# A change to a kernel

A Trainium2 kernel in raw Bass. Each change is traced through the code before it is run; then its result is given, and at the end why.

## The inputs

From the reference program:

~~~python
D_MODEL = 1024
BATCH = 1
SEQ = 1024
DEPTH = 1
MLA_HEADS = 8
MLA_NOPE = 64
MLA_ROPE = 32
MLA_V = 64
MLA_QK = MLA_NOPE + MLA_ROPE
MLA_Q_RANK = 256
MLA_KV_RANK = 128
RET_HEADS = 4
RET_DK = 64
RET_DV = 128
CHUNK = 128
Q_BLOCK = 128
D_FF = 4 * D_MODEL
ROPE_BASE = 10000.0
EPS = 1e-5
MLA_WIDTH = MLA_HEADS * MLA_V
RET_WIDTH = RET_HEADS * RET_DV
MIX_WIDTH = MLA_WIDTH + RET_WIDTH
ALPHA = (2.0 * DEPTH) ** 0.25
BETA = (8.0 * DEPTH) ** -0.25
IN_SPLITS = (MLA_Q_RANK, MLA_KV_RANK, MLA_ROPE,
             RET_HEADS * RET_DK, RET_HEADS * RET_DK, RET_WIDTH, RET_WIDTH)
IN_WIDTH = sum(IN_SPLITS)
IN_OFFSETS = tuple(int(v) for v in np.cumsum(IN_SPLITS)[:-1])
DEPTH_2 = 2
GRID_W = 64
CTX_LEN = 256
EPS_2 = 1e-6
A_WIDTH = D_MODEL // 2
A_CONV_W = 31
B_GROUPS = 4
B_WIDTH = D_MODEL // 2
B_GROUP_DIM = B_WIDTH // B_GROUPS
C_WIDTH = D_MODEL // 2
C_CONV_W = 3
HEAD_DIM = 64
N_Q_HEADS = (D_MODEL // 2) // HEAD_DIM
N_KV_HEADS = max(N_Q_HEADS // 4, 1)
WINDOW = 128
def setup_inputs(seed=0):
    out = dict(first_inputs(seed))
    for name, value in second_inputs(seed + 1).items():
        if name != "x":
            out[name + "_2"] = value
    return out
def setup_inputs(seed=0):
    import zlib
    import numpy as np
    out = dict(_drawn_inputs(seed))
    spreads = {}
    factors = {'ln_in_b': 2.671,
     'b_ada': 5.873,
     'mla_q_norm': 8.0,
     'w_uq': 7.744,
     'mla_kv_norm': 8.0,
     'ret_gn_g': 8.0,
     'ret_gn_b': 8.0,
     'ln1_b': 2.723,
     'ln2_b': 2.805,
     'ctx_2': 44.679,
     'c_ctx_2': 3.06,
     'e_norm_2': 8.0,
     'e_b_mod_2': 5.225,
     'e_a_conv_b_2': 8.0,
     'e_a_ln_g_2': 8.0,
     'e_a_ln_b_2': 8.0,
     'e_a_pw_b_2': 8.0,
     'o_norm_2': 7.707,
     'o_b_mod_2': 3.638,
     'o_sink_2': 8.0,
     'final_norm_2': 24.638}
    for name, (base, spread) in spreads.items():
        noise = np.random.default_rng([zlib.crc32(name.encode()), seed]).standard_normal(out[name].shape)
        drawn = base * np.exp(spread * noise) if base else spread * noise
        out[name] = __import__('jax').numpy.asarray(drawn.astype(out[name].dtype))
    for name, factor in factors.items():
        out[name] = (out[name] * factor).astype(out[name].dtype)
    return out
~~~

## The kernel

This version passes the check below. Parts that the changes do not touch are left out, as marked.

~~~python
from contextlib import ExitStack
import concourse.bass as bass
import numpy as np
from concourse import mybir
F32 = mybir.dt.float32
F32R = mybir.dt.float32r
BF16 = mybir.dt.bfloat16
I32 = mybir.dt.int32
ALU = mybir.AluOpType
ACT = mybir.ActivationFunctionType
AX = mybir.AxisListType
P = 128
D = 1024
KT = D // P
# ... lines 15 to 109 left out
def build_program(nc, A, out):
    ctx = ExitStack()
    with ctx:
# ... lines 113 to 117 left out
        def S(name):
            mine = named.setdefault(current[0], {})
            if name not in mine:
                mine[name] = banks_of_signals[current[0] % 2][len(mine)]
            return mine[name]
# ... lines 123 to 129 left out
        RAW = [at(f"RAW{s}", [P, KT, P], F32, 32 * kb + 4 * kb * s) for s in range(2)]
        WH = [at(f"WH{s}", [P, KT, P], F32R, 40 * kb + 4 * kb * s) for s in range(2)]
        WL = [at(f"WL{s}", [P, KT, P], F32R, 48 * kb + 4 * kb * s) for s in range(2)]
# ... lines 133 to 173 left out
        raw_used = [whole(f"raw_used{s}") for s in range(2)]
        w_split = [whole(f"w_split{s}") for s in range(2)]
# ... lines 176 to 178 left out
        w_high = whole("w_high")
# ... lines 180 to 192 left out
        def stage(name, progs, raw=None, units=0, dmas=(), per_unit=1):
            n_raw = sum(2 * n for n, _ in raw or [])
            stages.append(dict(name=name, progs=progs, raw=raw or [], r0=count["raw"], u0=count["unit"],
# ... lines 196 to 199 left out
        def info(name):
            return next(s for s in stages if s["name"] == name)
        def cols(w, c0):
            return lambda s, i: w[:, bass.ds(c0 + i * 256 + s * P, P)].rearrange("(k p) n -> p k n", p=P)
        def load_unit(sp, r2, s, src, view):
            need(sp, raw_used[s], r2)
            sp.dma_start(view, src).then_inc(raw_loaded[s], 16)
        def split_unit(pool, s, r2, u2):
            pool.wait_ge(raw_loaded[s], r2 * 16 + 16)
            need(pool, unit_done[s], u2)
            pool.sem_inc(split_begun, 1)
            pool.tensor_scalar(WH[s][:], RAW[s][:], 1.0, 0.0, ALU.mult, ALU.add).then_inc(w_high, 1)
            pool.wait_ge(w_high, u2 * 2 + s + 1)
            need(pool, w_split[s], u2)
            pool.tensor_tensor(WL[s][:], RAW[s][:], WH[s][:].bitcast(F32), ALU.subtract).then_inc(w_split[s], 1)
            pool.wait_ge(w_split[s], u2 + 1)
            pool.sem_inc(raw_used[s], 1)
        def split_one(pool, r, U, k):
            raw, hi, lo = RAW[r % 2][:, 0:k, :], WH[U % 2][:, 0:k, :], WL[U % 2][:, 0:k, :]
            pool.wait_ge(raw_loaded[r % 2], (r // 2) * 16 + 16)
            need(pool, unit_done[U % 2], U // 2)
            pool.tensor_scalar(hi, raw, 1.0, 0.0, ALU.mult, ALU.add).then_inc(w_high, 1)
            pool.wait_ge(w_high, U + 1)
            need(pool, w_split[U % 2], U // 2)
            pool.tensor_tensor(lo, raw, hi.bitcast(F32), ALU.subtract).then_inc(w_split[U % 2], 1)
            pool.wait_ge(w_split[U % 2], U // 2 + 1)
            pool.sem_inc(raw_used[r % 2], 1)
        def split_pairs(pool, r0, u0, n_pairs, per_unit):
            turns(pool, n_pairs, lambda i: [split_unit(pool, s, i * per_unit + r0 // 2, i + u0 // 2)
                                            for s in range(2)])
        def gemm_unit(pe, s, u2, T, acts, order=range(KT), ready=None, side=None):
# ... lines 231 to 233 left out
            pe.wait_ge(w_split[s], u2 + 1)
            need(pe, unit_freed[s], u2)
            for j, k in enumerate(order):
                if ready and k in ready:
                    pe.wait_ge(*ready[k])
                for part, i in ((WH, 0), (WH, 1), (WL, 0)):
                    first, last = j == 0 and part is WH and i == 0, j == KT - 1 and part is WL
# ... lines 241 to 245 left out
            if side and not ready:
                for k in range(KT):
                    for part, i in ((WH, 0), (WH, 1), (WL, 0)):
                        m = pe.matmul(M[s][:, 0:CTX], part[s][:, k, :], side[i][:, k, :],
                                      start=k == 0 and part is WH and i == 0, stop=k == KT - 1 and part is WL)
            m.then_inc(unit_done[s], 1)
        def lead_in(name, T, signal, tiles=range(KT), freed=None, side=None):
            def first_unit(pe):
# ... lines 254 to 256 left out
                gemm_unit(pe, 0, info(name)["u0"] // 2, T, (HH, HL),
                          [k for k in range(KT) if k not in ready] + list(tiles), ready, side)
            return first_unit
        def gemm_pairs(pe, u0, n_pairs, T, acts, led=False, side=None):
# ... lines 261 to 279 left out
        class Modulation:
# ... lines 281 to 293 left out
            def rows(self, dve, q):
# ... lines 295 to 309 left out
                dve.sem_inc(vec_used[g % 2], 1)
# ... lines 311 to 345 left out
        def start_sp(sp, r0):
# ... lines 347 to 352 left out
        def start_dve(dve):
            dve.memset(ONES[:], 1.0).then_inc(S("ones"), 1)
            dve.wait_ge(moved, info("start")["dma_end"])
# ... lines 356 to 370 left out
            for t in range(0, NT, 2):
                dve.tensor_scalar(XT[:, t, :], XT[:, t, :], MV[:, t, 0:1], RS[:, t:t + 1], ALU.subtract,
# ... lines 373 to 381 left out
            dve.sem_inc(ada_added, 1)
# ... lines 383 to 394 left out
            def low(f):
                dve.wait_ge(S("li_hi"), f + 1)
                dve.tensor_tensor(HL[:, f, :], T32L[f % 4][:], HH[:, f, :].bitcast(F32), ALU.subtract)\
                   .then_inc(S("li_lo"), 1)
            t32(0)
            for f in range(0, KT, 2):
                if f + 2 < KT:
                    t32(f + 2)
                low(f)
                low(f + 1)
            dve.wait_ge(S("li_lo"), KT)
            dve.sem_inc(ada_added, 1)
        def start_act(act):
            act.wait_ge(moved, info("start")["dma_end"])
# ... lines 409 to 501 left out
        def angles(dve, q, half):
# ... lines 503 to 505 left out
            def step(ins):
# ... lines 507 to 509 left out
            step(dve.tensor_copy(TURN[:], POSI[:, c]))
            step(dve.tensor_scalar(ang[:, c], TURN[:], vec(inv), None, ALU.mult))
            step(dve.tensor_scalar(TURN[:], ang[:, c], 1.0 / (2.0 * np.pi), MAGIC, ALU.mult, ALU.add))
            step(dve.tensor_scalar(TURN[:], TURN[:], -MAGIC, None, ALU.add))
            for part in TWO_PI_PARTS:
                step(dve.scalar_tensor_tensor(out=ang[:, c], in0=TURN[:], scalar=-part, in1=ang[:, c], op0=ALU.mult,
                                              op1=ALU.add))
            step(dve.tensor_scalar(ang[:, c], ang[:, c], PI_SAFE, -PI_SAFE, ALU.min, ALU.max))
# ... lines 518 to 536 left out
        def win_dve(dve):
            u0 = info("win")["u0"]
# ... lines 539 to 564 left out
        def win_act(act):
            u0 = info("win")["u0"]
# ... lines 567 to 588 left out
        def win_pe(pe):
            u0 = info("win")["u0"]
# ... lines 591 to 607 left out
        def win_sp(sp, r0):
            for j in range(4):
                load_unit(sp, (r0 + j) // 2, j % 2, win_unit(j), RAW[j % 2][:])
# ... lines 611 to 613 left out
            for j in range(16):
                if 2 <= j < 10:
                    sp.dma_start(SPILL[:, j - 2, :], X[:, j - 2, :]).then_inc(x_spilled, 16)
                if j >= 4:
                    load_unit(sp, (r0 + j) // 2, j % 2, win_unit(j), RAW[j % 2][:])
# ... lines 619 to 622 left out
        def win_pool(pool):
            r0, u0 = info("win")["r0"], info("win")["u0"]
            for j in range(16):
                if j < 2:
                    pool.wait_ge(ada_added, j + 1)
                split_one(pool, r0 + j, u0 + j, KT)
# ... lines 629 to 673 left out
        def rpre_dve(dve):
# ... lines 675 to 679 left out
            dve.wait_ge(moved, info("rpre")["dma_end"])
# ... lines 681 to 730 left out
        def ret_dve(dve):
# ... lines 732 to 767 left out
            for h in range(RET_HEADS):
                for c in range(NT):
                    o = VT[:, c, h * P:(h + 1) * P]
                    q = 4 * c + h
                    dve.tensor_scalar(o, o, MV[:, q, 0:1], RS[:, q:q + 1], ALU.subtract, ALU.mult)\
# ... lines 773 to 777 left out
            for h in range(RET_HEADS):
# ... lines 779 to 781 left out
                dve.tensor_tensor(HL[:, 4 + h, :], RG[:, h, :], HH[:, 4 + h, :].bitcast(F32),
                                  ALU.subtract).then_inc(S("ret_lo"), 1)
# ... lines 784 to 824 left out
        def ret_pool(pool):
            pool.wait_ge(moved, info("ret")["dma_end"])
# ... lines 827 to 846 left out
            for n, ((hi, lo), src) in enumerate(parts):
                pool.wait_ge(mla_split, n + 2)
                pool.tensor_tensor(lo, src, hi.bitcast(F32), ALU.subtract).then_inc(mla_split, 1)
# ... lines 850 to 853 left out
        causal, before = MASKS[:, P:2 * P], MASKS[:, 2 * P:3 * P]
# ... lines 855 to 902 left out
        def spread(pe, j):
            take(pe)
            if j == 0:
                pe.wait_ge(moved, info("mla")["dma_end"])
# ... lines 907 to 1034 left out
        def rope_rows(pe, h, high):
            j = h // 2
            if j == 0:
                pe.wait_ge(*((S("ml_rope_first"), 32) if high else (S("ml_rope_in0"), 32)))
# ... lines 1039 to 1042 left out
        def mla_act(act):
            def high(tiles, j, src, done):
# ... lines 1045 to 1047 left out
            def q_high(j):
                act.wait_ge(*((S("ml_qp"), j) if j else (mla_lead, 1)))
                high(QHT, j, M[1] if j else G[0], S("ml_qhi"))
            def k_high(j):
                act.wait_ge(*((S("ml_kp"), j) if j else (mla_lead, 2)))
                high(KHT, j, M[1] if j else G[1], S("ml_khi"))
            def v_high(j):
# ... lines 1055 to 1062 left out
                act.sem_inc(S("ml_free"), 1)
# ... lines 1064 to 1066 left out
            def put_row(h, c):
# ... lines 1068 to 1071 left out
                act.sem_inc(S("ml_free"), 1)
            def chunk(h, c):
# ... lines 1074 to 1097 left out
                act.sem_inc(S("ml_num"), 1)
# ... lines 1099 to 1140 left out
        def mla_dve(dve):
            def low(tiles, highs, j, src, ready, done):
                for odd in range(2):
                    b = (2 * j + odd) % 4
                    dve.wait_ge(ready, 2 * j + odd + 1)
                    dve.tensor_tensor(tiles[b][0:NOPE, :], src[64 * odd:64 * odd + 64, :],
                                      highs[b][0:NOPE, :].bitcast(F32), ALU.subtract).then_inc(done, 1)
                if j:
                    dve.wait_ge(done, 2 * j + 2)
                    dve.sem_inc(S("ml_free"), 1)
            def q_low(j):
                low(QLT, QHT, j, M[1] if j else G[0], S("ml_qhi"), S("ml_qlo"))
            def k_low(j):
                low(KLT, KHT, j, M[1] if j else G[1], S("ml_khi"), S("ml_klo"))
            def rope_plain(r):
# ... lines 1156 to 1159 left out
                if r:
                    dve.wait_ge(S("ml_rot"), 3 * r + 1)
                    dve.sem_inc(S("ml_free"), 1)
            def rope_swapped(r):
# ... lines 1164 to 1166 left out
                dve.sem_inc(S("ml_free"), 1)
                dve.tensor_tensor(QROT[:], QROT[:], QTMP[:], ALU.add).then_inc(S("ml_rot"), 1)
            def rope_low(r):
                dve.wait_ge(S("ml_qrh"), r + 1)
                dve.tensor_tensor(QR[r][1][:], QROT[:], QR[r][0][:].bitcast(F32), ALU.subtract).then_inc(S("ml_qr"), 1)
# ... lines 1172 to 1182 left out
            def normal(j):
# ... lines 1184 to 1186 left out
                dve.sem_inc(S("ml_free"), 1)
            def out_low(j):
                dve.wait_ge(S("ml_outh"), j + 1)
                dve.tensor_tensor(HL[:, j, :], NUM[j][:], HH[:, j, :].bitcast(F32), ALU.subtract).then_inc(S("ml_out"), 1)
# ... lines 1191 to 1227 left out
        def mla_pool(pool):
            r = slice(NOPE, MLA_QK)
            pool.wait_ge(mla_split, N_SPLIT)
            for b in range(4):
# ... lines 1232 to 1235 left out
                pool.tensor_tensor(KLT[b][r, :], KR[r, :], KHT[b][r, :].bitcast(F32), ALU.subtract).then_inc(S("ml_kr"), 1)
# ... lines 1237 to 1267 left out
        def out_part(pe, f, ks, ready=None):
            U, s = info("oout")["u0"] + f, f % 2
            if ks[0] == 0:
                pe.wait_ge(w_split[s], U // 2 + 1)
                need(pe, unit_freed[s], U // 2)
            for k in ks:
                if ready and k >= 4:
                    pe.wait_ge(S(ready), k - 3)
                for part, moving in ((WH, HH), (WH, HL), (WL, HH)):
                    for n in range(2):
                        m = pe.matmul(G[s][:, 512 * n:512 * n + 512], part[s][:, k, :],
                                      moving[:, k, 512 * n:512 * n + 512], start=(k == 0 and part is WH and moving is HH),
                                      stop=(k == KT - 1 and part is WL))
            if ks[-1] == KT - 1:
                m.then_inc(unit_done[s], 1)
        def turn_stage(tag, att, tile0, gate, tmp):
# ... lines 1284 to 1296 left out
            def dve_(dve):
# ... lines 1298 to 1303 left out
                def low(j):
                    dve.wait_ge(S(tag + "_hi"), j + 1)
                    dve.tensor_tensor(HL[:, tile0 + j, :], tmp[j % 2][:], HH[:, tile0 + j, :].bitcast(F32),
                                      ALU.subtract).then_inc(S(tag + "_lo"), 1)
                gated(0)
                gated(1)
                for j in range(2, 4):
                    low(j - 2)
                    gated(j)
                low(2)
                low(3)
# ... lines 1315 to 1323 left out
        def out_stage(name, w, X_, gate, led):
# ... lines 1325 to 1333 left out
            def dve_(dve):
                u0 = info(name)["u0"]
# ... lines 1336 to 1348 left out
            def act_(act):
                u0 = info(name)["u0"]
# ... lines 1351 to 1356 left out
            def pe_(pe):
                for i in range(1, 4):
                    for s in range(2):
                        gemm_unit(pe, s, i + info(name)["u0"] // 2, SEQ, (HH, HL))
# ... lines 1361 to 1424 left out
        def wf_U(i):
            return info("wf")["u0"] + i
# ... lines 1427 to 1429 left out
        def wf_sp(sp, r0):
            for i, (kind, c, f, n) in enumerate(WF):
                r = r0 + i
# ... lines 1433 to 1435 left out
                load_unit(sp, r // 2, r % 2, src.rearrange("(k p) n -> p k n", p=P),
                          RAW[r % 2][:, 0:4 if kind == "b" else 8, :])
# ... lines 1438 to 1446 left out
        def wf_pool(pool):
            r0 = info("wf")["r0"]
            pool.wait_ge(mla_values, N_PAIR)
            for i, (kind, c, f, n) in enumerate(WF):
                split_one(pool, r0 + i, wf_U(i), 4 if kind == "b" else 8)
        def wf_unit(pe, i):
            kind, c, f, n = WF[i]
            U, s = wf_U(i), wf_U(i) % 2
            if kind == "o":
                need(pe, unit_freed[s], U // 2 - 1)
                if i in (2, 3):
                    pe.wait_ge(w_high, U + 1)
                    for part, moving in ((WH, HH), (WH, HL), (WL, HH)):
                        if part is WL:
                            pe.wait_ge(w_split[s], U // 2 + 1)
                        for k in range(KT):
                            m = pe.matmul(G[s][:, wf_bank(i)], part[s][:, k, :], moving[:, k, half(n)],
                                          start=(k == 0 and part is WH and moving is HH), stop=(k == KT - 1 and part is WL))
                    m.then_inc(unit_done[s], 1)
                    return
                pe.wait_ge(w_split[s], U // 2 + 1)
            else:
                pe.wait_ge(w_split[s], U // 2 + 1)
# ... lines 1470 to 1475 left out
            for j, k in enumerate(order):
# ... lines 1477 to 1481 left out
                for part, moving in ((WH, hi), (WH, lo), (WL, hi)):
                    for h in ((0, 1) if n == 2 else (n,)):
                        m = pe.matmul(G[s][:, wf_bank(i) if kind == "o" else half(h)], part[s][:, k, :], moving[:, half(h)],
                                      start=(j == 0 and part is WH and moving is hi),
                                      stop=(j == len(order) - 1 and part is WL))
            m.then_inc(unit_done[s], 1)
        def wf_lead(pe):
            def products(s, k):
                for part, moving in ((WH, HH), (WH, HL), (WL, HH)):
                    m = pe.matmul(G[s][:, half(0)], part[s][:, k, :], moving[:, k, half(0)],
                                  start=(k == 4 and part is WH and moving is HH), stop=(k == 3 and part is WL))
                return m
            for s in range(2):
                pe.wait_ge(w_split[s], wf_U(s) // 2 + 1)
# ... lines 1496 to 1679 left out
        def wf_dve(dve):
            def freed(u):
                U = wf_U(WF_AT[u])
# ... lines 1683 to 1702 left out
            def feed_low(u):
# ... lines 1704 to 1706 left out
                dve.tensor_tensor(FLT[k][:, cc], T2[a % 2][:, cc], FHT[k][:, cc].bitcast(F32), ALU.subtract)\
# ... lines 1708 to 1735 left out
            def low(f, h):
                dve.wait_ge(S("l1_hi"), KT * h + f + 1)
                dve.tensor_tensor(HL[:, f, half(h)], HT[f % 2][:], HH[:, f, half(h)].bitcast(F32), ALU.subtract)\
# ... lines 1739 to 1763 left out
            for f in range(1, KT):
                scaled("l1", f, 0)
                low(f - 1, 0)
# ... lines 1767 to 1769 left out
            low(KT - 1, 0)
# ... lines 1771 to 1779 left out
            for f in range(1, KT):
                scaled("l1", f, 1)
                low(f - 1, 1)
                evict_ff(("b", 0, f - 1, 0))
            low(KT - 1, 1)
# ... lines 1785 to 1794 left out
            def en_low(f, h):
                dve.wait_ge(S("en_hi"), KT * h + f + 1)
                dve.tensor_tensor(HL[:, f, half(h)], ET[f % 2][:], HH[:, f, half(h)].bitcast(F32), ALU.subtract)\
# ... lines 1798 to 1814 left out
            def context_low():
                for i in range(2):
                    dve.wait_ge(S("cx_hi"), i + 1)
                    dve.tensor_tensor(HLC[:, 4 * i:4 * i + 4, :], TCX[i][:], HHC[:, 4 * i:4 * i + 4, :].bitcast(F32),
                                      ALU.subtract).then_inc(S("cx_lo"), 1)
# ... lines 1820 to 1865 left out
                rms_add(f - 1, 1)
                if f + 2 < KT:
                    en_scaled(f + 2, 0)
                if f + 1 < KT:
                    en_low(f + 1, 0)
            rms_add(KT - 1, 1)
            en_inverse(1)
            en_scaled(0, 1)
            for f in range(1, KT):
                en_scaled(f, 1)
                en_low(f - 1, 1)
            en_low(KT - 1, 1)
        stage("wf", dict(lead=wf_lead, act=wf_act, pe=wf_pe, dve=wf_dve, sp_free=wf_sp, pool=wf_pool),
              raw=[(len(WF) // 2, None)], units=len(WF))
        VB, GB = at("VB", [P, 4, SEQ], F32, 0), at("GB", [P, 4, SEQ], F32, 16 * kb)
        VBC, GBC, GAC = [Z(n, [P, 4, CTX], F32, 4 * i) for i, n in enumerate(("VBC", "GBC", "GAC"))]
        GA = Z("GA", [P, 4, SEQ], F32, 12)
        ACC, ACCC = Z("ACC", [P, SEQ], F32, 28), Z("ACCC", [P, CTX], F32, 32)
        UC = Z("UC", [P, 4, CTX + 2 * PAD], F32, 52)
        U = Z("U", [P, 4, SEQ + 2 * PAD], F32, 57)
        SG, SGC = Z("SG", [P, SEQ], F32, 73.5), Z("SGC", [P, CTX], F32, 77.5)
        xe_out = whole("xe_out")
        def ein_first(pe):
            u0 = info("ein")["u0"]
            for s in range(2):
                pe.wait_ge(w_split[s], u0 // 2 + 1)
                pe.wait_ge(unit_freed[s], u0 // 2)
            pe.wait_ge(S("cx_lo"), 2)
            for n in range(2):
                for k in range(KT):
                    pe.wait_ge(S("en_lo"), KT * n + k + 1)
                    for s in range(2):
                        for part, a, b in ((WH, HH, HHC), (WH, HL, HLC), (WL, HH, HHC)):
                            first, last = k == 0 and part is WH and a is HH, k == KT - 1 and part is WL
                            m = pe.matmul(G[s][:, half(n)], part[s][:, k, :], a[:, k, half(n)], start=first, stop=last)
                            if n == 0:
                                m = pe.matmul(M[s][:, 0:CTX], part[s][:, k, :], b[:, k, :], start=first, stop=last)
                        if n and k == KT - 1:
                            m.then_inc(unit_done[s], 1)
                if n == 0:
                    en_sum_pe(pe, 1)
        ein_cols = [x for j in range(4) for x in (512 + P * j, P * j)] + \
            [1536 + P * j for j in range(4)] + [2048 + P * j for j in range(4)] + [1024 + P * j for j in range(4)]
        def conv(dve, a, b):
            for q in range(a, b):
                j, k = divmod(q, CONV_W)
                wk = V[:, VEC["conv_w"] + j * CONV_W + k:VEC["conv_w"] + j * CONV_W + k + 1]
                if k == 0:
                    dve.wait_ge(S("ein_u"), 1 + j + 1)
                    if j:
                        dve.wait_ge(S("ein_cv"), 2 * j)
                for i, (u, acc, T) in enumerate(((U, ACC, SEQ), (UC, ACCC, CTX))):
                    tap = S(("ein_tap", "ein_ctap")[i])
                    if q:
                        dve.wait_ge(tap, q)
                        if i == 0:
                            dve.wait_ge(S("ein_ctap"), q)
                    if k == 0:
                        dve.tensor_scalar(acc[:], u[:, j, k:k + T], wk, vec("conv_b", j), ALU.mult, ALU.add)\
                           .then_inc(tap, 1)
                    else:
                        dve.scalar_tensor_tensor(out=acc[:], in0=u[:, j, k:k + T], scalar=wk, in1=acc[:], op0=ALU.mult,
                                                 op1=ALU.add).then_inc(tap, 1)
                if k == CONV_W - 1:
                    for i, (u, acc, T) in enumerate(((U, ACC, SEQ), (UC, ACCC, CTX))):
                        dve.wait_ge(S(("ein_tap", "ein_ctap")[i]), q + 1)
                        dve.tensor_copy(u[:, j, 0:T], acc[:]).then_inc(S("ein_cv"), 1)
        def ein_dve(dve):
            u0 = info("ein")["u0"]
            for u, T in ((U, SEQ), (UC, CTX)):
                dve.memset(u[:, :, 0:PAD], 0.0).then_inc(S("ein_pad"), 1)
                dve.memset(u[:, :, PAD + T:2 * PAD + T], 0.0).then_inc(S("ein_pad"), 1)
            dve.wait_ge(S("ein_pad"), 4)
            dve.sem_inc(S("ein_u"), 1)
            step = 0
            for j in range(4):
                unit_ready(dve, u0 + 2 * j + 1)
                dve.wait_ge(unit_freed[0], u0 // 2 + j + 1)
                dve.tensor_tensor(U[:, j, PAD:PAD + SEQ], G[1][:], SG[:], ALU.mult).then_inc(S("ein_m"), 1)
                dve.tensor_tensor(UC[:, j, PAD:PAD + CTX], M[1][:, 0:CTX], SGC[:], ALU.mult).then_inc(S("ein_m"), 1)
# ... lines 1946 to 1954 stand in the diff
            r, U_ = info("ein")["r0"] + i, info("ein")["u0"] + i
            if 4 <= i < 20:
                act.wait_ge(raw_loaded[r % 2], (r // 2) * 16 + 16)
                act.wait_ge(unit_done[U_ % 2], U_ // 2)
# ... lines 1959 to 1978 stand in the diff
            for j in range(4):
                unit_ready(act, u0 + 2 * j)
                if j:
                    act.wait_ge(S("ein_u"), j + 1)
                act.activation(SG[:], G[0][:], ACT.Sigmoid).then_inc(S("ein_a"), 1)
                act.activation(SGC[:], M[0][:, 0:CTX], ACT.Sigmoid).then_inc(S("ein_a"), 1)
                n += 2
                act.wait_ge(S("ein_a"), n)
                act.sem_inc(unit_freed[0], 1)
                if j == 0:
                    for f in (0, 4):
                        act.dma_start(SPILL[:, f:f + 4, :], X[:, f:f + 4, :]).then_inc(xe_out, 16)
                ein_high(act, 2 * j + 2)
                ein_high(act, 2 * j + 3)
            act.wait_ge(xe_out, 32)
            act.dma_start(FW[:], A["e_b_fw"].rearrange("g d e -> d g e")).then_inc(fw_in, 16)
            act.dma_start(DFTD[:], A["dft_d"]).then_inc(fw_in, 16)
            for j in range(12):
                U_ = u0 + 8 + j
                unit_ready(act, U_)
                f = ACT.Copy if j < 4 else ACT.Silu
                act.activation((VB, GB, GA)[j // 4][:, j % 4, :], G[U_ % 2][:], f).then_inc(S("ein_a"), 1)
                act.activation((VBC, GBC, GAC)[j // 4][:, j % 4, :], M[U_ % 2][:, 0:CTX], f).then_inc(S("ein_a"), 1)
                n += 2
                act.wait_ge(S("ein_a"), n)
                act.sem_inc(unit_freed[U_ % 2], 1)
                ein_high(act, 10 + j)
            val_act(act)
        def ein_pe(pe):
            with pe.Fori(1, 10) as i:
                for s in range(2):
                    gemm_unit(pe, s, i + info("ein")["u0"] // 2, SEQ, (HH, HL), side=(HHC, HLC))
            val_pe(pe)
        def ein_src(j):
            return A["e_w_in"][:, ein_cols[j]:ein_cols[j] + P].rearrange("(k p) n -> p k n", p=P)
        stage("ein", dict(lead=ein_first, act=ein_act, dve=ein_dve, pool=ein_pool,
                          pe=ein_pe),
              raw=[(1, lambda s, i, j=j: ein_src(2 * j + s)) for j in range(10)], units=20)
        N_FOLD = 5
        VP_, VQ_ = Z("EVP", [P, N_FOLD, 512], F32, 80), Z("EVQ", [P, N_FOLD, 512], F32, 112)
        VPC, VQC = Z("VPC", [P, 2, 512], F32, 36), Z("VQC", [P, 2, 512], F32, 44)
        FW, DFTD = Z("FW", [P, 4, P], F32, 33), Z("DFTD", [P, 256], F32, 35)
        PQ, VD = Z("PQ", [P, 4, 2, P], F32, 99), Z("VD", [P, 4, 3 * P], F32, 73.5)
        EVT = [Z(f"EVT{s}", [P, 256], F32, 90 + s) for s in range(2)]
        EV = [Z(f"EV{s}", [P, 512], F32, 28 + 2 * s) for s in range(2)]
        YB = [Z("YB0", [P, SEQ], F32, 32), Z("YB1", [P, SEQ], F32, 122)]
        YBC, EVC = Z("YBC", [P, 4, CTX], F32, 140), Z("EVC", [P, 512], F32, 138)
        AR, ARC = Z("AR", [P, SEQ], F32, 73.5), Z("ARC", [P, CTX], F32, 77.5)
        ASQ = [Z(f"ASQ{s}", [P, SEQ], F32, 128 + 4 * s) for s in range(2)]
        ASQC = [Z(f"ASQC{s}", [P, CTX], F32, 136 + s) for s in range(2)]
        FOUR = RAW[0][:].rearrange("p k n -> p (k n)").rearrange("p (t n) -> p t n", t=2)
        ODD = [RAW[1][:].rearrange("p k n -> p (k n)"), Z("ODD1", [P, SEQ], F32, 107)[:]]
        TWO, DFC = Z("TWO", [P, 512], F32, 94), Z("DFC", [P, 2, CTX], F32, 92)
        tab_loaded = whole("tab_loaded")
        fw_in, xc_back, x_late = whole("fw_in"), whole("xc_back"), whole("x_late")
        sums_of = ((U, AR, ASQ, SEQ), (UC, ARC, ASQC, CTX))
        N_VAL = N_FOLD + 2
        FOLD = [("four", 0), ("four", 1), ("odd", 0), ("odd", 1), ("two", 0)]
        DFT = [("a", t) for t in range(N_FOLD)] + [("b", t) for t in range(4)] + [("c", 0), ("c", 1), ("b", 4)]
        N_PW = 4
        def val_tile(t):
            if t < N_FOLD:
                return (VB, VP_, VQ_, t)
            return VBC, VPC, VQC, t - N_FOLD
        def val_rows(t, g):
            if t >= N_FOLD:
                rows = VBC[:, g, t - N_FOLD:t - N_FOLD + 2 * P - 1:2]
                return rows, rows
            kind, i = FOLD[t]
            if kind == "four":
                rows = VB[:, g, 4 * P * i:4 * P * i + 4 * P - 3:4]
                return rows, rows
# ... lines 2051 to 2065 stand in the diff
                    for i in range(n):
                        m = pe.matmul(dst[:, i * w:(i + 1) * w], ONES[:], u[:, j, i * w:(i + 1) * w], start=(j == 0),
                                      stop=(j == 3))
            return m
        def val_pe(pe):
            u0 = info("ein")["u0"]
            pe.wait_ge(fw_in, 32)
            for s in range(2):
                pe.wait_ge(unit_freed[s], u0 // 2 + 10)
            pe.wait_ge(S("ein_cv"), 6)
            mean_sums(pe, range(3))
            for q in range(2):
                for g in range(4):
                    m = pe.matmul(G[q][:, g * P:(g + 1) * P], DFTD[:, q * P:(q + 1) * P], FW[:, g, :], start=True,
                                  stop=True)
            m.then_inc(S("val_pq"), 1)
            pe.wait_ge(S("val_pqs"), 2)
            for t in range(N_VAL):
                if t >= 2:
                    pe.wait_ge(S("val_v"), 2 * (t - 1))
                if t == 2:
                    pe.wait_ge(S("val_d"), 8)
                    pe.wait_ge(S("val_s"), 8)
                for g in range(4):
                    ps, (even, odd) = G[t % 2][:, g * 256:(g + 1) * 256], val_rows(t, g)
                    if even is odd:
                        m = pe.matmul(ps, even, PQ[:, g, :, :].rearrange("p a b -> p (a b)"), start=True, stop=True)
                    else:
                        pe.matmul(ps[:, 0:P], even, PQ[:, g, 0, :], start=True, stop=True)
                        m = pe.matmul(ps[:, P:2 * P], odd, PQ[:, g, 1, :], start=True, stop=True)
                m.then_inc(S("val_p"), 1)
        def val_act(act):
            act.wait_ge(S("val_pq"), 1)
            for q in range(2):
                act.activation(PQ[:, :, q, :], G[q][:, 0:512].rearrange("p (g n) -> p g n", n=P), ACT.Copy,
                               scale=float(SEQ) ** -0.5).then_inc(S("val_pqs"), 1)
            for t in range(N_VAL):
                _, vp, vq, tt = val_tile(t)
                act.wait_ge(S("val_p"), t + 1)
                both_ = G[t % 2][:].rearrange("p (g q n) -> p g q n", g=4, q=2)
                for q, vv in enumerate((vp, vq)):
                    act.activation(vv[:, tt, :].rearrange("p (g n) -> p g n", n=P), both_[:, :, q, :], ACT.Copy,
                                   scale=1.0 if t < N_FOLD else float(SEQ // CTX) ** 0.5).then_inc(S("val_v"), 1)
        def ef_bank(par, g):
            return (G, M)[g // 2][par][:, 512 * (g % 2):512 * (g % 2) + 512]
        def ef_sp(sp, r0):
            load_unit(sp, r0 // 2, 0, A["dft_four"].rearrange("(t p) n -> p t n", p=P), FOUR)
            load_unit(sp, r0 // 2, 1, A["dft_odd"][0:P, :], ODD[0])
            gate(sp, current[0])
            sp.dma_start(ODD[1], A["dft_odd"][P:2 * P, :]).then_inc(tab_loaded, 16)
            sp.dma_start(TWO[:], A["dft_two"]).then_inc(tab_loaded, 16)
            sp.dma_start(DFC[:].rearrange("p t n -> p (t n)"), A["dft_c"]).then_inc(tab_loaded, 16)
            r0 += 2
            for j in range(N_PW):
                load_unit(sp, (r0 + j) // 2, j % 2, A["e_a_pw_w"][:, j * P:(j + 1) * P].rearrange("(k p) n -> p k n", p=P),
                          RAW[j % 2][:, 0:4, :])
        def ef_pe(pe):
            r0 = info("ef")["r0"]
            def transform(kind, t):
                if kind == "c":
                    if t == 0:
                        pe.wait_ge(S("ef_y"), 2)
                    for g in range(4):
                        for q, vv in enumerate((VPC, VQC)):
                            m = pe.matmul(G[t][:, g * P:(g + 1) * P], vv[:, t, g * P:(g + 1) * P],
                                          DFC[:, t, q * P:(q + 1) * P], start=(q == 0), stop=(q == 1))
                    if t == 1:
                        m.then_inc(S("ef_c"), 1)
                    return
                part, i = FOLD[t]
                if kind == "a":
                    if t in (0, 2):
                        pe.wait_ge(raw_loaded[t // 2], 16 * (r0 // 2 + 1))
                    elif part == "odd":
                        pe.wait_ge(tab_loaded, 48)
                elif t == 0:
                    pe.wait_ge(S("ef_sd"), 2)
                tab = FOUR[:, i, :] if part == "four" else ODD[i] if part == "odd" else TWO[:]
                w = 512 if part == "odd" else 256
                for g in ((0, 1) if kind == "a" else (2, 3)):
# ... lines 2146 to 2152 left out
                elif kind == "b" and t in (1, 2):
                    m.then_inc(raw_used[t - 1], 1)
# ... lines 2155 to 2161 left out
            r0 += 2
            for j in range(N_PW):
                pe.wait_ge(raw_loaded[j % 2], 16 * ((r0 + j) // 2 + 1))
# ... lines 2165 to 2169 left out
                for k in range(4):
                    for n in range(2):
                        pe.matmul(G[j % 2][:, n * 512:(n + 1) * 512], RAW[j % 2][:, k, :],
# ... lines 2173 to 2175 left out
                for k in range(4):
                    m = pe.matmul(M[j % 2][:, 0:CTX], RAW[j % 2][:, k, :], UC[:, k, 0:CTX], start=(k == 0), stop=(k == 3))
                m.then_inc(raw_used[j % 2], 1)
# ... lines 2179 to 2218 left out
        def ef_dve(dve):
# ... lines 2220 to 2264 left out
            r0 = info("ef")["r0"] + 2
            for j in range(N_PW):
                dve.wait_ge(raw_used[j % 2], (r0 + j) // 2 + 1)
# ... lines 2268 to 2273 left out
                dve.tensor_tensor(HL[:, j, :], GA[:, j, :], HH[:, j, :].bitcast(F32), ALU.subtract)\
                   .then_inc(S("ep_part"), 1)
                dve.tensor_tensor(HLC[:, j, :], GAC[:, j, :], HHC[:, j, :].bitcast(F32), ALU.subtract)\
                   .then_inc(S("ep_part"), 1)
                dve.wait_ge(S("ep_part"), 2 * j + 2)
                dve.sem_inc(S("ep_lo"), 1)
        def ef_pool(pool):
            for n, g in enumerate((0, 1, None, 2, 3)):
# ... lines 2282 to 2284 left out
                if g is None:
                    pool.tensor_tensor(HLC[:, 4:8, :], YBC[:], HHC[:, 4:8, :].bitcast(F32), ALU.subtract)\
                        .then_inc(S("ef_lo"), 1)
                else:
                    pool.tensor_tensor(HL[:, 4 + g, :], YB[g % 2][:], HH[:, 4 + g, :].bitcast(F32), ALU.subtract)\
# ... lines 2290 to 2292 left out
        EO = [(f, n) for n in range(2) for f in range(KT)]
# ... lines 2294 to 2302 left out
        def eo_U(i):
            return info("eo")["u0"] + i
        def eo_unit(pe, i, ready=None):
            f, n = EO[i]
            U_, s = eo_U(i), i % 2
            pe.wait_ge(w_split[s], U_ // 2 + 1)
            need(pe, unit_freed[s], U_ // 2)
            order = list(range(KT)) if ready is None else list(range(4, KT)) + list(range(4))
            for j, k in enumerate(order):
                if ready and k < 4:
                    pe.wait_ge(S(ready), k + 1)
                for part, a, b in ((WH, HH, HHC), (WH, HL, HLC), (WL, HH, HHC)):
                    first, last = j == 0 and part is WH and a is HH, j == KT - 1 and part is WL
# ... lines 2316 to 2327 left out
        def eo_pe(pe):
# ... lines 2329 to 2335 left out
            for j in range(2):
                i = len(EO) + j
                U_, s = eo_U(i), i % 2
                if j == 0:
                    pe.wait_ge(S("ck_lo"), 1)
                pe.wait_ge(w_split[s], U_ // 2 + 1)
                pe.wait_ge(unit_freed[s], U_ // 2)
                for k in range(KT):
                    for part, a in ((WH, HHC), (WH, HLC), (WL, HHC)):
                        m = pe.matmul(G[s][:, 0:CTX], part[s][:, k, :], a[:, k, :], start=(k == 0 and part is WH and a is HHC),
                                      stop=(k == KT - 1 and part is WL))
# ... lines 2347 to 2353 left out
        def eo_dve(dve):
# ... lines 2355 to 2381 left out
            def low(f, n):
                dve.wait_ge(S("on_hi"), KT * n + f + 1)
                dve.tensor_tensor(HL[:, f, half(n)], T32H[f % 2][:], HH[:, f, half(n)].bitcast(F32), ALU.subtract)\
                   .then_inc(S("on_lo"), 1)
            dve.wait_ge(moved, info("ef")["dma_end"])
# ... lines 2387 to 2399 left out
            low(0, 0)
# ... lines 2401 to 2407 left out
            for f in (2, 4):
                scaled(f, 0)
                low(f - 1, 0)
                scaled(f + 1, 0)
                low(f, 0)
# ... lines 2413 to 2415 left out
            low(5, 0)
            dve.wait_ge(S("ck_hi"), 1)
            dve.tensor_tensor(HLC[:], T32C[:], HHC[:].bitcast(F32), ALU.subtract).then_inc(S("ck_lo"), 1)
# ... lines 2419 to 2421 left out
            low(6, 0)
            low(7, 0)
# ... lines 2424 to 2429 left out
            for f in range(1, KT):
                scaled(f, 1)
                low(f - 1, 1)
            low(KT - 1, 1)
        def eo_act(act):
# ... lines 2435 to 2437 left out
            def square(f, n):
                U_ = eo_U(KT * n + f)
                act.wait_ge(unit_freed[U_ % 2], U_ // 2 + 1)
# ... lines 2441 to 2493 left out
            U_ = eo_U(len(EO) + 1)
            act.wait_ge(unit_freed[U_ % 2], U_ // 2 + 1)
            act.sem_inc(S("ck_v"), 1)
# ... lines 2497 to 2500 left out
        def eo_sp(sp, r0):
            for i, (f, n) in enumerate(EO + [(0, 2), (1, 2)]):
                w, c0 = (A["o_w_in"], O_K + P * f) if n == 2 else (A["e_w_out"], P * f)
                load_unit(sp, (r0 + i) // 2, i % 2, w[:, c0:c0 + P].rearrange("(k p) n -> p k n", p=P), RAW[i % 2][:])
        stage("eo", dict(lead=eo_first, act=eo_act, pe=eo_pe, dve=eo_dve, sp_free=eo_sp), raw=[(len(EO) // 2 + 1, None)],
              units=len(EO) + 2)
        def odd_first(pe):
            u0 = info("odd")["u0"]
            for n in range(2):
                for s in range(2):
                    if n == 0:
                        pe.wait_ge(w_split[s], u0 // 2 + 1)
                        pe.wait_ge(unit_freed[s], u0 // 2)
                    for k in range(KT):
                        if s == 0 and (n or k == 0):
                            pe.wait_ge(S("on_lo"), KT + k + 1 if n else KT)
                        for part, a in ((WH, HH), (WH, HL), (WL, HH)):
                            m = pe.matmul(G[s][:, half(n)], part[s][:, k, :], a[:, k, half(n)],
                                          start=(k == 0 and part is WH and a is HH), stop=(k == KT - 1 and part is WL))
# ... lines 2520 to 2551 left out
        def odd_freed(eng, j):
            U_ = info("odd")["u0"] + j
            eng.wait_ge(unit_freed[U_ % 2], U_ // 2 + 1)
        def odd_pe(pe):
            u2 = info("odd")["u0"] // 2
# ... lines 2557 to 2574 left out
        def odd_act(act):
            u0 = info("odd")["u0"]
# ... lines 2577 to 2579 left out
            def high(j):
# ... lines 2581 to 2589 left out
            high(0)
            act.wait_ge(S("ov_tr"), 1)
            high(1)
            act.wait_ge(S("oj_lo"), 1)
            act.activation(WVT[:].rearrange("p t n -> p (t n)"), M[1][:], ACT.Copy).then_inc(S("ov_out"), 1)
            for j in range(3, 6):
                evict(j, OQ[j - 2])
                high(j - 1)
            for j in range(6, 22, 2):
# ... lines 2599 to 2603 left out
                if j == 6:
                    high(5)
# ... lines 2606 to 2625 left out
        def odd_dve(dve):
            u0 = info("odd")["u0"]
            dve.memset(SX[:, :, 0:1], 0.0).then_inc(S("odd_z"), 1)
            dve.memset(SX[:, :, SEQ + 1:SEQ + 2], 0.0).then_inc(S("odd_z"), 1)
            def low(j):
                src, hi, lo = split_parts(j)
                dve.wait_ge(S("oj_hi"), j + 1)
                dve.tensor_tensor(lo[:], src[:], hi[:].bitcast(F32), ALU.subtract).then_inc(S("oj_lo"), 1)
            dve.wait_ge(win_in, 48)
            for i in range(5):
                rope_dve(dve, "or", i, OK[:] if i == 0 else OQ[i - 1][:], WC[:], WS[:], OTMP[:])
                for j in ((0, 1) if i == 0 else (i + 1,)):
                    low(j)
            for j in range(8):
# ... lines 2640 to 2646 left out
                dve.sem_inc(unit_freed[1], 1)
                if j >= 4:
                    three_taps(dve, j - 4)
        def odd_sp(sp, r0):
            low, high = slice(0, 64), slice(64, P)
            def move(dst, dst_rows, src, src_rows, signal):
                sp.dma_start(dst[dst_rows, :].bitcast(F32), src[src_rows, :].bitcast(F32)).then_inc(signal, 16)
            def out_of(j):
                sp.wait_ge(S("oj_lo"), j + 1)
                moved_j = S(f"oj_moved{j % 2}")
                if j < 2:
                    for two in ((KH2, KL2), (KCH2, KCL2))[j]:
                        move(two[1], high, two[0], high, moved_j)
                        move(two[1], low, two[0], high, moved_j)
                else:
                    move(QA[j + 2], high, QA[j - 2], high, moved_j)
                    move(QA[j + 2], low, LO[j - 2], high, moved_j)
            def into(j):
                n = 64 + 32 * (j // 2) if j >= 2 else 64
                sp.wait_ge(S(f"oj_moved{j % 2}"), n)
                if j < 2:
                    for two in ((KH2, KL2), (KCH2, KCL2))[j]:
                        move(two[0], high, two[0], low, S("oj_last"))
                else:
                    move(QA[j - 2], high, LO[j - 2], low, S("oj_last"))
            for j in range(26):
                view = RAW[j % 2][:]
# ... lines 2674 to 2678 left out
                if kind == "q":
                    sp.wait_ge(raw_used[j % 2], (r0 + j) // 2)
# ... lines 2681 to 2686 left out
                else:
                    load_unit(sp, (r0 + j) // 2, j % 2, A["o_w_in"][:, c0:c0 + P].rearrange("(k p) n -> p k n", p=P),
# ... lines 2689 to 2699 left out
        def wa_pool(pool):
            for j in range(4):
                pool.tensor_scalar(HH[:, j, :], CB[:, j, :], 1.0, 0.0, ALU.mult, ALU.add).then_inc(oc_hi, 1)
                pool.wait_ge(oc_hi, j + 1)
                pool.tensor_tensor(HL[:, j, :], CB[:, j, :], HH[:, j, :].bitcast(F32), ALU.subtract).then_inc(oc_lo, 1)
# ... lines 2705 to 2776 left out
        def wa_dve(dve):
            dve.tensor_scalar(NSINK[:], vec("sink", 0, N_Q), -1.0, None, ALU.mult).then_inc(S("wa_nsink"), 1)
            dve.wait_ge(S("wa_nsink"), 1)
            def smax(i):
# ... lines 2781 to 2787 left out
                if h == N_Q - 1:
                    dve.wait_ge(S("wa_neg"), i + 1)
                    dve.tensor_tensor(WSINK[:, n % 2, :], WNEG[:, n % 2, :], NSINK[:], ALU.subtract)\
# ... lines 2791 to 2850 left out
        def st_first(pe):
            for f in range(KT):
                U_ = info("oout")["u0"] + f
                pe.wait_ge(unit_freed[U_ % 2], U_ // 2 + 1)
# ... lines 2855 to 2866 left out
        def st_dve(dve):
# ... lines 2868 to 2870 left out
            dve.wait_ge(moved, info("wa")["dma_end"])
# ... lines 2872 to 2905 left out
        def _(sp):
            for n, st in enumerate(stages):
# ... lines 2908 to 2911 left out
                if "sp_free" in st["progs"]:
                    st["progs"]["sp_free"](sp, st["r0"])
                    continue
                r = st["r0"]
                for n_pairs, src in st["raw"]:
                    if n_pairs == 1:
                        for s in range(2):
                            load_unit(sp, r // 2, s, src(s, 0), RAW[s][:])
                    else:
                        def pair(i, r=r, src=src):
                            for s in range(2):
                                load_unit(sp, i + r // 2, s, src(s, i), RAW[s][:])
# ... lines 2924 to 2926 left out
        def _(pool):
            for n, st in enumerate(stages):
# ... lines 2929 to 2936 left out
                elif st["units"]:
                    split_pairs(pool, st["r0"], st["u0"], st["units"] // 2, st["per_unit"])
# ... lines 2939 to 2992 left out
~~~

## The check

Each version is built for the chip and then run in the instruction-level simulator with its race detector on. The run must end, and the outputs must be finite and agree with the reference within bounds. A version can fail by a data race, a semaphore race, a deadlock, NaN or inf, wrong values, a read of memory that it has not written, or a refusal by the build. The simulator fills memory that was never written with NaN and refuses most reads of bytes that still belong to an earlier tile. The race detector takes semaphore waits and drains, with what follows from them, as order. Queue order serves between TensorE's matmuls and transposes, except in the row-tile case below; on another engine it does not order a compute instruction's write after an earlier compute instruction's read, whatever the distance. It also counts as data races, when nothing orders them, two engines on one PSUM bank and 32-partition quadrant, reads included; two matmuls from different row tiles of one tiling mode into one bank and quadrant; and two Pool instructions in which different Q7 cores both read or both write the same 16 partitions, the cores being counted from each operand's start partition. A wait on an engine's compute instruction covers its earlier compute instructions. Most reads of SBUF or PSUM bytes last written under another tensor's name are refused, padding included.

## Change 1, to the kernel above

~~~diff
--- before.py
+++ after.py
@@ -1946,9 +1946,19 @@
                 dve.wait_ge(S("ein_m"), 2 * j + 2)
                 dve.sem_inc(S("ein_u"), 1)
                 dve.sem_inc(unit_freed[1], 1)
+                if j:
+                    ein_low(dve, 2 * j + 3)
                 if j < 3:
-                    conv(dve, step, step + 14)
-                    step += 14
+                    conv(dve, step, step + 7)
+                    ein_low(dve, 2 * j + 4)
+                    conv(dve, step + 7, step + 12)
+                    step += 12
+            for i in range(10, 20):
+                conv(dve, step, step + 7)
+                ein_low(dve, i)
+                if i < 14:
+                    val_fold(dve, i - 10)
+                step += 7
             conv(dve, step, 4 * CONV_W)
         ein_wh = whole("ein_high")
         def ein_high(act, i):
@@ -1959,20 +1969,17 @@
                 act.activation(WH[U_ % 2][:], RAW[r % 2][:], ACT.Copy).then_inc(ein_wh, 1)
         def ein_pool(pool):
             r0, u0 = info("ein")["r0"], info("ein")["u0"]
-            for i in range(20):
-                r, U_ = r0 + i, u0 + i
-                if i < 4:
-                    split_one(pool, r, U_, KT)
-                    continue
-                pool.wait_ge(ein_wh, i - 3)
-                pool.sem_inc(w_high, 1)
-                pool.wait_ge(w_split[U_ % 2], U_ // 2)
-                pool.tensor_tensor(WL[U_ % 2][:], RAW[r % 2][:], WH[U_ % 2][:].bitcast(F32), ALU.subtract)\
-                    .then_inc(w_split[U_ % 2], 1)
-                pool.wait_ge(w_split[U_ % 2], U_ // 2 + 1)
-                pool.sem_inc(raw_used[r % 2], 1)
-                if 10 <= i < 14:
-                    val_fold(pool, i - 10)
+            for i in range(4):
+                split_one(pool, r0 + i, u0 + i, KT)
+        def ein_low(dve, i):
+            r, U_ = info("ein")["r0"] + i, info("ein")["u0"] + i
+            dve.wait_ge(ein_wh, i - 3)
+            dve.sem_inc(w_high, 1)
+            dve.wait_ge(w_split[U_ % 2], U_ // 2)
+            dve.tensor_tensor(WL[U_ % 2][:], RAW[r % 2][:], WH[U_ % 2][:].bitcast(F32), ALU.subtract)\
+               .then_inc(w_split[U_ % 2], 1)
+            dve.wait_ge(w_split[U_ % 2], U_ // 2 + 1)
+            dve.sem_inc(raw_used[r % 2], 1)
         def ein_act(act):
             u0 = info("ein")["u0"]
             n = 0
@@ -2051,15 +2058,15 @@
             first, step = (2 * P * i + 1, 2) if kind == "odd" else (2, 4)
             at_ = P * i if kind == "odd" else 2 * P
             return VB[:, g, first:first + step * (P - 1) + 1:step], VD[:, g, at_:at_ + P]
-        def val_fold(pool, j):
-            pool.wait_ge(S("ein_m"), 8)
-            pool.wait_ge(S("ein_a"), 9 + 2 * j)
+        def val_fold(dve, j):
+            dve.wait_ge(S("ein_m"), 8)
+            dve.wait_ge(S("ein_a"), 9 + 2 * j)
             for at_, n, first, step in ((0, 2 * P, 1, 2), (2 * P, P, 2, 4)):
                 low = VB[:, j, first:first + step * (n - 1) + 1:step]
                 high = VB[:, j, SEQ - first:SEQ - first - step * (n - 1) - 1:-step]
-                pool.tensor_tensor(VD[:, j, at_:at_ + n], low, high, ALU.subtract).then_inc(S("val_d"), 1)
-                pool.wait_ge(S("val_d"), 2 * j + 1 + at_ // (2 * P))
-                pool.tensor_tensor(low, low, high, ALU.add).then_inc(S("val_s"), 1)
+                dve.tensor_tensor(VD[:, j, at_:at_ + n], low, high, ALU.subtract).then_inc(S("val_d"), 1)
+                dve.wait_ge(S("val_d"), 2 * j + 1 + at_ // (2 * P))
+                dve.tensor_tensor(low, low, high, ALU.add).then_inc(S("val_s"), 1)
         def mean_sums(pe, tiles):
             for j in tiles:
                 for dst, u, n, w in ((M[0], U, 2, 512), (M[1], UC, 1, CTX)):
~~~

### Trace

1. The diff, hunk by hunk.
 - `ein_dve`: inside the j loop it adds `ein_low(dve, 2 * j + 3)` for j ≥ 1. For j < 3 it runs conv in 7 + 5 taps around `ein_low(dve, 2 * j + 4)`. A new loop i = 10..19 runs 7 taps, `ein_low`, and `val_fold` for i < 14.
 - `ein_pool`: it keeps only `split_one` for units 0..3. The low half of units 4..19 (WL, RAW, WH; semaphores `ein_wh`, `w_high`, `w_split`, `raw_used`) moves to `ein_low` on VectorE.
 - `val_fold`: the same operations on VB and VD, with `val_d` and `val_s`, now on VectorE.

2. Tap counts. j = 0, 1, 2 takes 12 taps each, so step = 36. Ten turns of 7 give 106. The final `conv(dve, step, 4 * CONV_W)` runs 106..123 (CONV_W is 31 according to A_CONV_W). At q = 31 the wait is `ein_u` ≥ 3; that tap falls in j = 2, after the third unit's increment has brought it to 4. At q = 62 it needs 4, and by then it holds 5. Every tap runs once, in order.

3. Unit counts. `split_one` covers 0..3. `ein_low(4)` is at j = 0; 5 and 6 at j = 1; 7 and 8 at j = 2; 9 at j = 3; 10..19 in the last loop. Each unit is done once, in order.

4. Deadlock, first trip: can `ein_low(4)` be served while VectorE is held in j = 0? It waits for `ein_wh` ≥ 1, from `ein_high(4)`, which ScalarE issues at its own j = 1. That needs unit 2, whose split is Pool's, and `act.wait_ge(S("ein_u"), j + 1)` = 2. VectorE has already raised `ein_u` to 2, and `unit_freed[1]` precedes conv too. RAW for r = 4 needs `raw_used[0]` from Pool's r = 2. It is served.

5. Middle trip: `ein_low(6)` at j = 1 needs ScalarE at its j = 2, hence unit 4 (low done at j = 0) and `ein_u` ≥ 3 (raised at j = 1). RAW r = 6 needs `raw_used` from r = 4, done. `ein_low(7)` at j = 2 needs unit 5, whose low was at j = 1. Unit 7 at j = 3 needs `ein_low(7)`, already done.

6. Last trips: `ein_low(10)` needs `ein_high(10)`, after ScalarE evicts unit 8, whose low was at j = 2. In general `ein_low(i)` needs unit i − 2, whose low is earlier on the same queue; `ein_low(19)` needs unit 17. `val_pe` waits `ein_cv` ≥ 6, reached after q = 92, with no wait back from VectorE. No cycle appears in the printed lines.

7. `val_fold` on VectorE. `ein_m` ≥ 8 has been waited for at j = 3, which ends the SG reads before VD takes those bytes. `ein_a` ≥ 9 + 2j covers the VB tile. The in-place add waits for `val_d` = 2j+1, then 2j+2, so the earlier subtract's reads are closed. The two folds touch odd indices, then indices 2 mod 4, which are disjoint. All operands are SBUF fp32 starting at partition 0, and the instruction has two tensor inputs, legal for VectorE.

8. `ein_low` data hazards. WH and RAW are covered by `ein_wh`, since `ein_high` waits on `raw_loaded`. The overwrite of WL[U % 2] needs the reader, unit i − 2, finished: `ein_high` waited on `unit_done[U_ % 2]` at `U_ // 2` before raising `ein_wh`. The F32R output by a VectorE subtract is the form other passing lows use, such as HL. `raw_used` comes after the wait on `w_split`. These close.

9. `w_high` now has two incrementing engines. Pool's `split_one` does `pool.tensor_scalar(...).then_inc(w_high, 1)` and then `pool.wait_ge(w_high, U + 1)`. VectorE does `dve.wait_ge(ein_wh, i - 3)`, `dve.sem_inc(w_high, 1)`. Is VectorE's first increment (unit 4) ordered after Pool's last such wait (unit 3)?

10. Values: before unit 3's high half, `w_high` is u0 + 3. Pool's wait for unit 3 is for u0 + 4. If VectorE's increment for unit 4 arrives first, the count is already u0 + 4 and Pool's wait passes while its own `tensor_scalar` into WH[1] may still be writing.

11. Search for an ordering. VectorE at j = 0 has waited for unit 1 and `unit_freed[0]`; neither involves unit 3's split. `ein_wh` ≥ 1 comes from ScalarE's `ein_high(4)`, which follows unit 2, `ein_u`, `raw_loaded[0]` for r = 4, and `unit_done[0]`. RAW r = 4 follows Pool's `raw_used[0]` for r = 2, which precedes unit 3's split in Pool's program. SP issues the load for r = 3 earlier than r = 4, but that does not order Pool's work on it. TensorE's unit 2 waits on `w_split[0]`, not `w_split[1]`. ScalarE's `ein_high(3)` emits nothing because of `if 4 <= i < 20`.

12. Could the wait inside `ein_low` close it? `dve.wait_ge(w_split[U_ % 2], U_ // 2)` stands after the increment, and for unit 4 it names `w_split[0]`, reached by unit 2. It says nothing of unit 3. For unit 5 VectorE has already seen unit 3 done through `unit_ready(dve, u0 + 3)`, so later increments are ordered. Only unit 4's increment is loose.

13. In the removed form, `pool.sem_inc(w_high, 1)` sat on Pool after `split_one` of unit 3, whose `w_high` wait had passed, so no increment could run ahead. That order left with the move.

14. Would it show in the data? Unit 2 on TensorE is a long run of matmuls, while Pool's split of unit 3 is two operations that can start beside it, so Pool normally gets there first and the values would probably come out right. The detector takes waits and drains, with what follows from them, as order, so the looseness stands regardless of timing.

15. Other shared semaphores: `w_split[0]` goes from Pool's unit 2 to VectorE's unit 4, ordered by unit 2 done; `w_split[1]` by unit 3 done. `raw_used` is ordered through the reload. How signal banks are cleared between stages is in lines left out.

16. Weighing: deadlock, tap counts, folds and WL hazards close on printed lines. The remaining fault is that Pool's wait on `w_high` for unit 3 can be met by VectorE's increment for unit 4, with nothing ordering the two. A data race on WH[1] would only follow from it. The forecast is a semaphore race.

Verdict before the run: it fails with a semaphore race (chance of passing: 13 in 100).

### Result

The version failed with a semaphore race.

~~~text
SemaphoreRace: DVE (I-7016) increments semaphore 225:w_high from 156 to 157 and is not ordered after Pool (I-2404)'s wait for it >= 156, which can be met by Pool (I-2402) (incremented it to 156) and also by this update: on hardware the wait may pass after either.
~~~

## Trying a fix

Steps 9 to 12 found it: Pool's I-2404 is unit 3's wait for `w_high` ≥ 156, and DVE's I-7016 is unit 4's increment to 157. `ein_low` must first wait for the preceding unit's `w_split`, which Pool raises behind that wait.

~~~diff
--- before.py
+++ after.py
@@ -1975,4 +1975,5 @@
             r, U_ = info("ein")["r0"] + i, info("ein")["u0"] + i
             dve.wait_ge(ein_wh, i - 3)
+            dve.wait_ge(w_split[(U_ - 1) % 2], (U_ - 1) // 2 + 1)
             dve.sem_inc(w_high, 1)
             dve.wait_ge(w_split[U_ % 2], U_ // 2)
~~~

For unit 4, `w_split[1]` ≥ 78 comes from Pool's unit 3 subtract, behind the `w_high` wait. That split needs unit 1 done and its RAW load, neither of which needs `ein_low(4)`, so no cycle arises. For later units VectorE has already waited for the same count. The printed neighbours on `w_split` and `raw_used` look ordered. A second fault in left-out lines, such as signal clearing between stages, is the main risk; passing is likely. Chance of passing: 84 in 100.

The patched version passed the check.

The run confirms that the one added wait removes the reported race and that no other fault shows in the simulator; the patched version was not run on a chip. The patch cures the fault and keeps the whole move. It gives up the overlap of unit 4's subtract with Pool's split of unit 3; for later units the wait is already met. By the code, waiting once for `w_split[1]` ≥ 78 before `ein_low(dve, 2 * j + 4)` at j = 0 should also serve; that form was not run.

## Why change 1 failed

The rule that decides is the message's, widened by the case of counted increments: an increment that a wait for at least a count did not count, but by which the wait can also be met, is safe only when ordered after that wait or after the increments it counted. VectorE's first increment had neither order.

Chip harm is unclear. The message says that on hardware the wait may pass after either increment, so it may pass before the high half is written, but the subtract it guards uses the same partitions and likely the same Q7 cores as the write. The Trainium skill's page "GPSIMD Engine Reference" says that a core starts the next instruction after its own share. Whether that covers data not yet landed is not settled. Not run.

The trace in hindsight. Steps 9 to 12 decided it. Recounted: conv ends its turns at 36 and 106, units 4 to 19 each get one `ein_low`, and unit 4's wait on `w_split[0]` is for 78, reached by unit 2. Step 14's timing estimate was a guess, and step 15 left the clearing of signal banks to unprinted lines. The patched version keeps the moved subtracts, folds and tap counts, so the doubts of steps 2 to 8 close for the simulator.

To carry over. When work that raises a shared counting semaphore moves to another engine, check that its first increment is ordered after the last wait the old engine makes on its own increments, or after the increments which that wait counts.
